# A change to a kernel

A Trainium2 kernel in Tile for eight cores. Each change is traced through the code before it is run; then its result is given, and at the end why.

## The inputs

From the reference program:

~~~python
D_MODEL = 1024
BATCH = 1
SEQ = 256
DEPTH = 1
N_HEADS_ATTN = 8
HEAD_DIM = 64
ATTN_WIDTH = N_HEADS_ATTN * HEAD_DIM
MOBA_BLOCK = 256
MOBA_TOPK = 3
Q_CHUNK = 32
ROPE_THETA = 500000.0
ROT_DIM = HEAD_DIM // 4
CONV_WIDTH = 512
CONV_K = 3
N_BRANCH = 2
IN_COLS = 3 * ATTN_WIDTH + 3 * CONV_WIDTH + N_BRANCH * D_MODEL
N_GROUPS = 4
EXPERTS_PER_GROUP = 8
N_EXPERTS = N_GROUPS * EXPERTS_PER_GROUP
TOPK_IN_GROUP = 2
D_EXPERT = 512
MOE_BLOCK = 128
N_MOD = 6
EPS = 1e-6
kernel_name = "hybrid_moba_shortconv_hmoe_block"
_drawn_inputs = setup_float32
def setup_float32(seed: int = 0) -> dict:
    key = jax.random.key(0)
    ks = jax.random.split(key, 24)
    L, D = DEPTH, D_MODEL
    f32 = jnp.float32
    nrm = lambda k, shape, s: jax.random.normal(k, shape, f32) * s
    return {
        "x": nrm(ks[0], (BATCH, SEQ, D), 1.0),
        "c": nrm(ks[1], (BATCH, D), 1.0),
        "w_ada": nrm(ks[2], (L, D, N_MOD * D), 0.5 * D ** -0.5),
        "b_ada": nrm(ks[3], (L, N_MOD * D), 0.02),
        "g_norm1": 1.0 + nrm(ks[4], (L, D), 0.02),
        "g_norm2": 1.0 + nrm(ks[5], (L, D), 0.02),
        "w_in": nrm(ks[6], (L, D, IN_COLS), D ** -0.5),
        "g_q": 1.0 + nrm(ks[7], (L, HEAD_DIM), 0.02),
        "g_k": 1.0 + nrm(ks[8], (L, HEAD_DIM), 0.02),
        "conv_w": nrm(ks[9], (L, CONV_K, CONV_WIDTH), CONV_K ** -0.5),
        "conv_b": nrm(ks[10], (L, CONV_WIDTH), 0.02),
        "w_pa": nrm(ks[11], (L, ATTN_WIDTH, D), ATTN_WIDTH ** -0.5),
        "w_pb": nrm(ks[12], (L, CONV_WIDTH, D), CONV_WIDTH ** -0.5),
        "w_o": nrm(ks[13], (L, D, D), D ** -0.5),
        "w_rg": nrm(ks[14], (L, D, N_GROUPS), D ** -0.5),
        "b_rg": nrm(ks[15], (L, N_GROUPS), 0.01),
        "w_re": nrm(ks[16], (L, D, N_EXPERTS), D ** -0.5),
        "b_re": nrm(ks[17], (L, N_EXPERTS), 0.01),
        "w1": nrm(ks[18], (L, N_EXPERTS, D, D_EXPERT), D ** -0.5),
        "w3": nrm(ks[19], (L, N_EXPERTS, D, D_EXPERT), D ** -0.5),
        "w2": nrm(ks[20], (L, N_EXPERTS, D_EXPERT, D), D_EXPERT ** -0.5),
    }
def setup_float32(seed=0):
    import zlib
    import numpy as np
    out = dict(_drawn_inputs(seed))
    spreads = {}
    factors = {'g_norm1': 5.427,
     'g_norm2': 27.151,
     'g_q': 64.0,
     'g_k': 64.0,
     'conv_b': 54.474,
     'b_rg': 200.0,
     'b_re': 64.0}
    for name, (base, spread) in spreads.items():
        noise = np.random.default_rng([zlib.crc32(name.encode()), seed]).standard_normal(out[name].shape)
        drawn = base * np.exp(spread * noise) if base else spread * noise
        out[name] = __import__('jax').numpy.asarray(drawn.astype(out[name].dtype))
    for name, factor in factors.items():
        out[name] = (out[name] * factor).astype(out[name].dtype)
    return out
def setup_inputs():
    return {k: jnp.asarray(v).astype(jnp.bfloat16) for k, v in setup_float32(0).items()}
~~~

## The kernel

This version passes the check below.

~~~python
import numpy as np
import concourse.bass as bass
import concourse.tile as tile
from concourse import mybir
ALL = ("core_a", "core_b", "hbm")
BF = mybir.dt.bfloat16
F16 = mybir.dt.float16
F32 = mybir.dt.float32
I32 = mybir.dt.int32
AF = mybir.ActivationFunctionType
ALU = mybir.AluOpType
AX = mybir.AxisListType
EPS = 1e-6
CAP = 32
PIECES = ((512, 256), (0, 512), (768, 256))
WIN = 6
ET = mybir.EngineType
ENGINES = (ET.Pool, ET.Activation, ET.PE, ET.DVE, ET.SP)
GROUPS = [list(range(8))]
def input_shard_spec():
    return {
        "w_ada": (None, None, ALL),
        "b_ada": (None, ALL),
        "conv_w": (None, None, ALL),
        "conv_b": (None, ALL),
        "w_pa": (None, None, ALL[1:]),
        "w_pb": (None, None, ALL[1:]),
        "w_o": (None, ALL[1:], None),
        "w_rg": (None, ALL, None),
        "w_re": (None, ALL, None),
        "w1": (None, ALL, None, None),
        "w3": (None, ALL, None, None),
        "w2": (None, ALL, None, None),
    }
def _const_tables():
    p = np.arange(128)
    pos = np.arange(256, dtype=np.float32)
    inv = (np.float32(500000.0) ** (-np.arange(0, 16, 2, dtype=np.float32) / np.float32(16))).astype(np.float32)
    ang = pos[:, None] * inv[None, :]
    cos, sin = np.cos(ang).astype(np.float32), np.sin(ang).astype(np.float32)
    both = np.concatenate([a.reshape(2, 128, 8).transpose(1, 0, 2).reshape(128, 16) for a in (cos, sin)], axis=1)
    return np.ascontiguousarray(both.astype(np.float32))
def kernel(tc, ins, outs):
    nc = tc.nc
    out = outs[0]
    pid = nc.partition_id()
    table = _const_tables()
    con_d = nc.inline_tensor(table, name="con_table")
    with (tc.sbuf_pool(name="sb", bufs=1) as sb, tc.psum_pool(name="ps", bufs=4) as ps,
          tc.psum_pool(name="ph", bufs=4) as ph):
        def T(shape, dt, name):
            return sb.tile(shape, dt, name=name)
        early = tc.sbuf_pool(name="early", bufs=1)
        early_p = early.__enter__()
        def TE(shape, dt, name):
            return early_p.tile(shape, dt, name=name)
        def P(shape, dt, name):
            return ps.tile(shape, dt, name=name, tag="bank")
        def PH(shape, dt, name):
            return ph.tile(shape, dt, name=name, tag="hold")
        class Ordered:
            def __init__(self, engine):
                self.engine = engine
            def __getattr__(self, name):
                f = getattr(self.engine, name)
                def call(*args, **kwargs):
                    i = f(*args, **kwargs)
                    self.last = tc.keep_in_program_order(i)
                    return i
                return call
        sp = Ordered(nc.sync)
        dma = sp.dma_start
        vec = Ordered(nc.vector)
        act = Ordered(nc.scalar)
        pool = nc.gpsimd
        pe = Ordered(nc.tensor)
        mm = pe.matmul
        tr = pe.transpose
        def after(i, j):
            tc.add_manual_dep(i.ins, j.ins.name,
                              mybir.DependencyInfo(mybir.DependencyClass.Sync, mybir.DependencyReason.DATA),
                              reason="order of loads")
        def mask(m, bits):
            vec.tensor_scalar(m.bitcast(I32), m.bitcast(I32), bits, None, op0=ALU.bitwise_and)
        act.preload_act_table_set("natural_log_exp_and_others")
        rows = T([14, 128], BF, "rows")
        rowsg = T([16, 128], BF, "rowsg")
        xt = TE([128, 2, 1024], BF, "xt")
        wada = TE([128, 8, 768], BF, "wada")
        wada_v = ins["w_ada"][0].rearrange("(k p) c -> p k c", p=128)
        win = TE([128, 8, 640], BF, "win")
        win_v = ins["w_in"][0].rearrange("(k p) c -> p k c", p=128)
        grow = T([1, 128], BF, "grow")
        crow = T([4, 128], BF, "crow")
        con = T([128, table.shape[1]], F32, "con")
        wro = T([128, 36], BF, "wro")
        wr = T([128, 8, 36], BF, "wr")
        def load_win64(j):
            return dma(out=win[:, :, 64 * j:64 * j + 64], in_=win_v[:, :, bass.ds(pid * 64 + 512 * j, 64)])
        def load_wada(i):
            return dma(out=wada[:, 2 * i:2 * i + 2, :], in_=wada_v[:, 2 * i:2 * i + 2, :])
        dma(out=xt[:, 0, :], in_=ins["x"][0, 0:128, :])
        dma(out=rows[0:8, :], in_=ins["c"][0].rearrange("(k p) -> k p", p=128))
        dma(out=xt[:, 1, :], in_=ins["x"][0, 128:256, :])
        dma(out=rows[8:14, :], in_=ins["b_ada"][0].rearrange("(k p) -> k p", p=128))
        load_wada(0)
        dma(out=rowsg[0:8, :], in_=ins["g_norm1"][0].rearrange("(k p) -> k p", p=128))
        load_wada(1)
        dma(out=rowsg[8:16, :], in_=ins["g_norm2"][0].rearrange("(k p) -> k p", p=128))
        load_wada(2)
        load_wada(3)
        dma(out=grow[:, 0:64], in_=ins["g_q"][0:1, :])
        dma(out=grow[:, 64:128], in_=ins["g_k"][0:1, :])
        for j in (1, 0, 2, 3, 5):
            load_win64(j)
        dma(out=wro[:, 0:4], in_=ins["w_rg"][0])
        dma(out=wro[:, 4:36], in_=ins["w_re"][0])
        dma(out=con[:], in_=con_d[:])
        dma(out=crow[0:3, 64:128], in_=ins["conv_w"][0])
        identf = T([128, 128], F32, "identf")
        identb = T([128, 128], BF, "identb")
        identh = T([128, 128], F16, "identh")
        idown = T([128, 16], BF, "idown")
        pool.memset(identf[:], 0.0)
        pool.affine_select(out=identf[:], in_=identf[:], compare_op=ALU.not_equal, fill=1.0, base=0,
                           pattern=[[-1, 128]], channel_multiplier=1)
        vec.tensor_copy(identb[:], identf[:])
        vec.tensor_copy(identh[:], identf[:])
        vec.tensor_copy(idown[:], identf[:, bass.ds(pid * 16, 16)])
        trib = T([128, 128], BF, "trib")
        pool.memset(trib[:], 0.0)
        pool.affine_select(out=trib[:], in_=trib[:], compare_op=ALU.is_ge, fill=-1e30, base=0,
                           pattern=[[-1, 128]], channel_multiplier=1)
        UO = T([128, 256], BF, "UO")
        pool.memset(UO[:], 1.0)
        pool.affine_select(out=UO[:, 0:128], in_=UO[:, 0:128], compare_op=ALU.is_ge, fill=0.0, base=0,
                           pattern=[[1, 128]], channel_multiplier=-1)
        onesb = T([128, 128], BF, "onesb")
        pool.memset(onesb[:], 1.0)
        ones1 = T([1, 128], F32, "ones1")
        pool.memset(ones1[:], 1.0)
        m49 = T([128, 1], F32, "m49")
        pool.memset(m49[:], float(-49 * np.log(2.0)))
        tiny = T([128, 1], F32, "tiny")
        pool.memset(tiny[:], 1e-30)
        onesf = T([128, 32], F32, "onesf")
        pool.memset(onesf[:], 1.0)
        epsc = T([128, 1], F32, "epsc")
        pool.memset(epsc[:], EPS)
        iota32 = T([128, 32], F32, "iota32")
        pool.iota(iota32[:], [[1, 32]], base=1, channel_multiplier=0, allow_small_or_imprecise_dtypes=True)
        rank1 = T([1, 1], I32, "rank1")
        vec.tensor_copy(rank1[:], iota32[0:1, bass.ds(pid, 1)])
        X = T([32, 32, 32], BF, "X")
        pool.tensor_copy(X[:], identf[0:32, 0:32].unsqueeze(2).to_broadcast([32, 32, 32]))
        u = T([128, 258], F32, "u")
        pool.memset(u[0:64, 0:2], 0.0)
        Wc = T([128, 8, 256], BF, "Wc")
        dense = T([128, 2, 128], F32, "dense")
        pool.memset(dense[:], 0.0)
        st = T([128, 5], F32, "st")
        pool.memset(st[:], 0.0)
        mod_s = T([128, 6], F32, "mod_s")
        mod = T([128, 8, 6], F32, "mod")
        yab = T([64, 8, 258], F16, "yab")
        YAB = T([128, 2064], F16, "YAB")
        YA = YAB[:, 0:1032].rearrange("p (q t) -> p q t", q=4)
        SM = T([5, 8], F32, "SM")
        PP = T([128, 4, 8, 128], F16, "PP")
        part = [PP[:, i] for i in range(2)]
        PR = [PP[:, 2 + i] for i in range(2)]
        FR = [T([128, 8, 128], F32, "FR%d" % i) for i in range(2)]
        h2t = T([32, 1024], BF, "h2t")
        x1t = T([32, 1024], BF, "x1t")
        cw = T([32, 36], F32, "cw")
        H2 = T([128, 2, 1024], BF, "H2")
        CW = T([128, 2, 36], F32, "CW")
        X1S = T([128, 2, 128], BF, "X1S")
        NP = range(len(PIECES))
        ys = [T([128, w], BF, "ys%d" % n) for n, (_, w) in enumerate(PIECES)]
        YR = [T([128, 8, w // 8], BF, "YR%d" % n) for n, (_, w) in enumerate(PIECES)]
        os_ = [T([128, 2, w // 8], BF, "os%d" % n) for n, (_, w) in enumerate(PIECES)]
        OA = [T([128, 2, 8, w // 8], BF, "OA%d" % n) for n, (_, w) in enumerate(PIECES)]
        H = slice(0, 64)
        with tc.collective(replica_groups=GROUPS,
                           shared_outs=[t[:] for t in (mod, wr, H2, CW, X1S, *FR, *YR, *OA)] + [YA, SM[:], *PR],
                           sems=17) as cc:
            s_mod, s_w, s_g, s_a, s_p0, s_p1, s_h, s_c, s_x0, s_x1, s_y0, s_y1, s_y2, s_o0, s_o1, s_o2, s_f = cc.sems
            bc = cc.remote_dma_broadcast_einops
            colp = P([128, 14], BF, "colp")
            tr(colp[:], rows[:], identb[0:14, 0:14])
            cols = T([128, 30], F32, "cols")
            vec.tensor_copy(cols[:, 0:14], colp[:])
            th = T([128, 8], F32, "th")
            act.activation(th[:], cols[:, 0:8], AF.Exp, scale=-1.0)
            vec.tensor_scalar(th[:], th[:], 1.0, None, op0=ALU.add)
            vec.reciprocal(th[:], th[:])
            sc = T([128, 8], F16, "sc")
            vec.tensor_mul(sc[:], cols[:, 0:8], th[:])
            ss = T([128, 2], F32, "ss")
            rst = T([128, 2], F32, "rst")
            xn = TE([128, 2, 1024], F16, "xn")
            tp = [PH([128, 4, 256], F16, "tp%d" % g) for g in range(2)]
            for t in range(2):
                act.activation(Wc[:, 0:4, :].rearrange("p a b -> p (a b)"), xt[:, t, :], AF.Square, accum_out=ss[:, t:t + 1])
                act.activation(rst[:, t:t + 1], ss[:, t:t + 1], AF.Ln, scale=1.0 / 1024, bias=epsc[:])
                act.activation(rst[:, t:t + 1], rst[:, t:t + 1], AF.Exp, scale=-0.5)
                vec.tensor_scalar(xn[:, t, :], xt[:, t, :], rst[:, t:t + 1], None, op0=ALU.mult)
            modp = P([128, 6], F32, "modp")
            def modp_mm(k):
                for i in range(6):
                    m = mm(modp[:, i:i + 1], lhsT=wada[:, k, 128 * i:128 * i + 128], rhs=sc[:, k:k + 1],
                           start=(k == 0 and i == 0), stop=(k == 7), skip_group_check=True)
                return m
            def x_tr(t):
                for k in range(8):
                    tr(tp[k // 4][:, k % 4, 128 * t:128 * t + 128], xn[:, t, 128 * k:128 * k + 128], identh[:])
            modp_mm(0)
            modp_mm(1)
            x_tr(0)
            modp_mm(2)
            modp_mm(3)
            x_tr(1)
            modp_mm(4)
            modp_mm(5)
            modp_mm(6)
            modp_mm(7)
            vec.tensor_add(mod_s[:], modp[:], cols[:, 8:14])
            i1 = bc(mod[:], mod_s[:], remote_sem=s_mod, repeat="R p f -> S p R f")
            iw = bc(wr[:], wro[:], remote_sem=s_w, repeat="R p f -> S p R f")
            load_win64(4)
            for i in range(2):
                dma(out=win[:, 4 * i:4 * i + 4, 384:640], in_=win_v[:, 4 * i:4 * i + 4, bass.ds(pid * 256 + 3072, 256)])
                if i == 0:
                    dma(out=crow[3:4, 64:128], in_=ins["conv_b"][0:1, :])
            wp = T([128, 4, 256], BF, "wp")
            loads, (rank,) = nc.values_load_multi_w_load_instructions(
                rank1[:], engines=(ET.SP,), min_val=1, max_val=8, skip_runtime_bounds_check_because="a core's index, only compared")
            for i in loads:
                tc.add_manual_dep(i.ins, sp.last.ins.name,
                                  mybir.DependencyInfo(mybir.DependencyClass.NoSync, mybir.DependencyReason.DATA),
                                  reason="in the order of the program")
            with tc.If(rank < 5) as cmp:
                dma(out=wp[:], in_=ins["w_pa"][0].rearrange("(p q) c -> p q c", q=4))
            with cmp.Else():
                dma(out=wp[:], in_=ins["w_pb"][0].rearrange("(p q) c -> p q c", q=4))
            wo = T([128, 2, 8, 128], BF, "wo")
            last = [dma(out=wo[:, i], in_=ins["w_o"][0, 128 * i:128 * i + 128].rearrange("p (k c) -> p k c", c=128)) for i in range(2)]
            brow = T([1, 36], BF, "brow")
            dma(out=brow[:, 0:4], in_=ins["b_rg"][0:1, :])
            dma(out=brow[:, 4:36], in_=ins["b_re"][0:1, :])
            def wload(out_, in_):
                i = dma(out=out_, in_=in_)
                if len(last) >= WIN:
                    after(i, last[-WIN])
                last.append(i)
            W1 = T([128, 4, 8, 512], BF, "W1")
            W3 = T([128, 4, 8, 512], BF, "W3")
            for (W, nm) in ((W1, "w1"), (W3, "w3")):
                for e in range(4):
                    v = ins[nm][0, e].rearrange("(k p) f -> p k f", p=128)
                    for i in range(8):
                        wload(W[:, e, i], v[:, i])
            cs4 = T([128, 2, 2, 2, 8], F32, "cs4")
            for i in range(2):
                pool.tensor_copy(cs4[:, i], con[:, 16 * i:16 * i + 16].rearrange("p (t d) -> p t d", t=2).unsqueeze(2)
                                 .to_broadcast([128, 2, 2, 8]))
            c4, s4 = (cs4[:, i].rearrange("p t a d -> p (t a d)") for i in range(2))
            jcol = T([128, 1], F32, "jcol")
            for q in range(4):
                pool.iota(jcol[32 * q:32 * q + 32], [[0, 1]], base=1, channel_multiplier=1, allow_small_or_imprecise_dtypes=True)
            xoT_p = P([128, 8, 32], F32, "xoT_p")
            for k in range(8):
                for h in range(2):
                    mm(xoT_p[:, k, 16 * h:16 * h + 16], lhsT=xt[:, h, 128 * k:128 * k + 128],
                       rhs=idown[:], start=(k == 0 and h == 0), stop=True, skip_group_check=True)
            xoT = T([128, 8, 32], F32, "xoT")
            act.copy(xoT[:], xoT_p[:])
            colg = P([128, 16], BF, "colg")
            tr(colg[:], rowsg[:], identb[0:16, 0:16])
            vec.tensor_copy(cols[:, 14:30], colg[:])
            grp = P([128, 128], F32, "grp")
            mm(grp[:], lhsT=onesb[0:1, :], rhs=grow[:], start=True, stop=True)
            grb = T([128, 2, 64], F32, "grb")
            act.copy(grb[:], grp[:].rearrange("p (a d) -> p a d", a=2))
            cc.wait_inc(s_mod, i1, acquire=[mod[:]])
            modf = mod[:].rearrange("p r f -> p (r f)")
            A1 = T([128, 8], F32, "A1")
            vec.scalar_tensor_tensor(A1[:], modf[:, 8:16], 1.0, cols[:, 14:22], op0=ALU.add, op1=ALU.mult)
            hT = TE([128, 8, 256], F16, "hT")
            KO = (0, 4, 1, 5, 2, 6, 3, 7)
            for k in KO:
                if k >= 4:
                    act.activation(hT[:, k, :], tp[k // 4][:, k % 4, :], AF.Identity, scale=A1[:, k:k + 1], bias=modf[:, k:k + 1])
                else:
                    vec.tensor_scalar(hT[:, k, :], tp[k // 4][:, k % 4, :], A1[:, k:k + 1], modf[:, k:k + 1],
                                      op0=ALU.mult, op1=ALU.add)
            vec.tensor_reduce(st[:, 4:5], modf[:, 16:24], axis=AX.X, op=ALU.max, apply_absolute_value=True)
            A2 = T([128, 8], F32, "A2")
            vec.scalar_tensor_tensor(A2[:], modf[:, 32:40], 1.0, cols[:, 22:30], op0=ALU.add, op1=ALU.mult)
            wrf = T([128, 8, 36], F32, "wrf")
            cc.wait_inc(s_w, iw, acquire=[wr[:]])
            pool.tensor_copy(wrf[:], wr[:])
            browf = T([1, 36], F32, "browf")
            pool.tensor_copy(browf[:], brow[:])
            shb = T([128, 8, 32], F32, "shb")
            pool.tensor_copy(shb[:], modf[:, 24:32].unsqueeze(2).to_broadcast([128, 8, 32]))
            qkvp = P([128, 2, 192], F32, "qkvp")
            for k in KO:
                for t in range(2):
                    mm(qkvp[:, t, :], lhsT=hT[:, k, 128 * t:128 * t + 128], rhs=win[:, k, 0:192],
                       start=(k == 0 and t == 0), stop=(k == 7), skip_group_check=True)
            cvx = PH([128, 2, 256], F32, "cvx")
            cvb = PH([128, 256], F32, "cvb")
            for k in range(8):
                for (a_, j) in ((0, 0), (1, 2)):
                    mm(cvx[H, a_, :], lhsT=win[:, k, 192 + 64 * j:256 + 64 * j], rhs=hT[:, k, :],
                       start=(k == 0 and a_ == 0), stop=(k == 7), skip_group_check=True)
            qk_ps = qkvp[:, :, 0:128].rearrange("p t (a d) -> p t a d", a=2)
            sq = T([128, 2, 2, 64], F32, "sq")
            act.activation(sq[:], qk_ps, AF.Square)
            qg = T([128, 2, 2, 64], F32, "qg")
            vec.tensor_mul(qg[:], qk_ps, grb[:].unsqueeze(1).to_broadcast([128, 2, 2, 64]))
            qss = T([128, 4], F32, "qss")
            vec.tensor_reduce(qss[:], sq[:].rearrange("p t a d -> p (t a) d"), axis=AX.X, op=ALU.add)
            scratch = Wc[:].rearrange("p a b -> p (a b)")
            act.activation(scratch[:, 0:128].rearrange("p (t d) -> p t d", t=2), qkvp[:, :, 128:192], AF.Square, scale=1.02, accum_out=st[:, 2:3])
            rq = T([128, 2, 2], F32, "rq")
            rqf = rq[:].rearrange("p t a -> p (t a)")
            act.activation(rqf, qss[:], AF.Ln, scale=1.0 / 64, bias=epsc[:])
            act.activation(rqf, rqf, AF.Exp, scale=-0.5)
            q16 = qg[:].rearrange("p t a d -> p (t a) d")[:, :, 0:16].rearrange("p f (h d) -> p f h d", h=2)
            ra = T([128, 4, 2, 8], F32, "ra")
            rb = T([128, 4, 2, 8], F32, "rb")
            c4v = c4.rearrange("p (f d) -> p f d", f=4).unsqueeze(2).to_broadcast([128, 4, 2, 8])
            s4v = s4.rearrange("p (f d) -> p f d", f=4).unsqueeze(2).to_broadcast([128, 4, 2, 8])
            vec.tensor_mul(ra[:], q16, c4v)
            vec.tensor_mul(rb[:], q16, s4v)
            vec.tensor_sub(q16[:, :, 0, :], ra[:, :, 0, :], rb[:, :, 1, :])
            vec.tensor_add(q16[:, :, 1, :], ra[:, :, 1, :], rb[:, :, 0, :])
            kr = T([128, 2, 64], F32, "kr")
            vec.tensor_mul(kr[:], qg[:, :, 1, :], rq[:, :, 1:2].to_broadcast([128, 2, 64]))
            rq8 = T([128, 2], F32, "rq8")
            vec.tensor_scalar(rq8[:], rq[:, :, 0], 0.125, None, op0=ALU.mult)
            xbs = T([128, 256], F32, "xbs")
            act.copy(xbs[H], cvx[H, 0, :])
            ccp = P([128, 4], BF, "ccp")
            tr(ccp[H, :], crow[:, 64:128], identb[0:4, 0:4])
            cc4 = T([128, 4], F32, "cc4")
            vec.tensor_copy(cc4[H], ccp[H])
            svp = P([1, 128], F32, "svp")
            tr(svp[:], st[:, 2:3], identf[:])
            svm = T([1, 1], F32, "svm")
            vec.tensor_reduce(svm[:], svp[:], axis=AX.X, op=ALU.max)
            qT_p = P([64, 256], F32, "qT_p")
            kT_p = P([64, 256], F32, "kT_p")
            for t in range(2):
                tr(qT_p[:, 128 * t:128 * t + 128], qg[:, t, 0, :], identf[:])
            for t in range(2):
                tr(kT_p[:, 128 * t:128 * t + 128], kr[:, t, :], identf[:])
            qT = T([64, 256], F32, "qT")
            kT = T([64, 256], F32, "kT")
            act.copy(qT[:], qT_p[:])
            vec.tensor_copy(kT[:], kT_p[:])
            rvp = P([128, 1], F32, "rvp")
            mm(rvp[:], lhsT=ones1[:], rhs=svm[:], start=True, stop=True)
            rv = T([128, 1], F32, "rv")
            act.activation(rv[:], rvp[:], AF.Ln, scale=2.0 ** -30, bias=tiny[:])
            act.activation(rv[:], rv[:], AF.Exp, scale=-0.5)
            mask(rv[:], 0x7F800000)
            vsc = T([64, 1], F32, "vsc")
            vec.reciprocal(vsc[:], rv[H])
            pool.tensor_copy(yab[:, 0:4, 256:258].bitcast(F32), vsc[:].unsqueeze(1).to_broadcast([64, 4, 1]))
            act.activation(scratch[:, 0:1024], wp[:].rearrange("p q c -> p (q c)"), AF.Square, scale=1.02 * 2.0 ** 8, accum_out=st[:, 0:1])
            scp = P([128, 3, 128], F32, "scp")
            mm(scp[:, 0, :], lhsT=identb[:], rhs=trib[:], start=True, stop=False, skip_group_check=True)
            mm(scp[:, 2, :], lhsT=identb[:], rhs=trib[:], start=False, stop=False, skip_group_check=True)
            mm(scp[:, 0, :], lhsT=qT[:, 0:128], rhs=kT[:, 0:128], start=False, stop=True, skip_group_check=True)
            mm(scp[:, 1:3, :], lhsT=qT[:, 128:256], rhs=kT[:], start=False, stop=True, skip_group_check=True)
            y0 = T([128, 256], F32, "y0")
            yb = T([128, 256], F32, "yb")
            vec.tensor_mul(u[H, 2:258], cvx[H, 1, :], xbs[H])
            for k in range(8):
                mm(cvb[H], lhsT=win[:, k, 256:320], rhs=hT[:, k, :], start=(k == 0), stop=(k == 7))
            gtp = PH([128, 2, 256], F32, "gtp")
            for j in (1, 0):
                for k in range(8):
                    mm(gtp[:, j, :], lhsT=win[:, k, 384 + 128 * j:512 + 128 * j], rhs=hT[:, k, :],
                       start=(k == 0 and j == 1), stop=(k == 7), skip_group_check=True)
            early.__exit__(None, None, None)
            late = tc.sbuf_pool(name="late", bufs=1, reuse_waits="tile")
            late_p = late.__enter__()
            W2 = late_p.tile([128, 4, 4, 1024], BF, name="W2")
            for (c0, cw_) in PIECES:
                for f2 in range(2):
                    for e in range(4):
                        v = ins["w2"][0, e].rearrange("(k p) f -> p k f", p=128)
                        for i in range(cw_ // 256):
                            wd = 2 // (cw_ // 256)
                            wload(W2[:, e, 2 * f2 + wd * i:2 * f2 + wd * i + wd, c0:c0 + cw_], v[:, 2 * f2 + wd * i:2 * f2 + wd * i + wd, c0:c0 + cw_])
            vsb = T([128, 2, 64], F16, "vsb")
            act.activation(vsb[:], qkvp[:, :, 128:192], AF.Copy, scale=rv[:])
            nmx = T([128, 2], F32, "nmx")
            vec.tensor_reduce(nmx[:, 0:1], scp[:, 0, :], axis=AX.X, op=ALU.max, negate=True)
            vec.tensor_reduce(nmx[:, 1:2], scp[:, 1:3, :].rearrange("p a k -> p (a k)"), axis=AX.X, op=ALU.max, negate=True)
            vec.tensor_mul(nmx[:], nmx[:], rq8[:])
            pex = T([128, 3, 128], F32, "pex")
            den = T([128, 2], F32, "den")
            pn = T([128, 3, 128], F16, "pn")
            act.activation(pex[:, 0, :], scp[:, 0, :], AF.Exp, scale=rq8[:, 0:1], bias=nmx[:, 0:1], accum_out=den[:, 0:1])
            act.activation(pex[:, 1:3, :], scp[:, 1:3, :], AF.Exp, scale=rq8[:, 1:2], bias=nmx[:, 1:2], accum_out=den[:, 1:2])
            act.activation(scratch, wo[:].rearrange("p b k c -> p (b k c)"), AF.Square, scale=1.02 * 2.0 ** 7.5, accum_out=st[:, 1:2])
            vec.tensor_scalar(y0[H], u[H, 2:258], cc4[H, 2:3], cc4[H, 3:4], op0=ALU.mult, op1=ALU.add)
            vec.scalar_tensor_tensor(y0[H], u[H, 1:257], cc4[H, 1:2], y0[H], op0=ALU.mult, op1=ALU.add)
            vec.scalar_tensor_tensor(y0[H], u[H, 0:256], cc4[H, 0:1], y0[H], op0=ALU.mult, op1=ALU.add)
            vec.reciprocal(den[:], den[:])
            vec.tensor_scalar(pn[:, 0, :], pex[:, 0, :], den[:, 0:1], None, op0=ALU.mult)
            vec.tensor_scalar(pn[:, 1:3, :], pex[:, 1:3, :], den[:, 1:2], None, op0=ALU.mult)
            vec.tensor_mul(yb[H], y0[H], cvb[H])
            vec.tensor_reduce(st[H, 3:4], yb[H], axis=AX.X, op=ALU.max, apply_absolute_value=True)
            ysc = T([64, 1], F32, "ysc")
            rsc = T([64, 1], F32, "rsc")
            vec.tensor_scalar(ysc[:], st[H, 3:4], 1e-30, None, op0=ALU.max)
            mask(ysc[:], 0x7F800000)
            vec.reciprocal(rsc[:], ysc[:])
            pool.tensor_copy(yab[:, 4:8, 256:258].bitcast(F32), ysc[:].unsqueeze(1).to_broadcast([64, 4, 1]))
            pool.tensor_mul(st[:, 3:5], st[:, 3:5], st[:, 3:5])
            pps = [PH([128, 2, 256], F32, "pp%d" % g) for g in range(4)]
            def keep_warm(n):
                for _ in range(n):
                    mm(pps[0][:], lhsT=wp[:, 0, 0:128], rhs=wp[:, 0:2, :], start=True, stop=True, skip_group_check=True)
            pT_p = P([128, 3, 128], F16, "pT_p")
            for b in range(3):
                tr(pT_p[:, b, :], pn[:, b, :], identh[:])
            pT = T([128, 3, 128], F16, "pT")
            vec.tensor_copy(pT[:], pT_p[:])
            vec.tensor_scalar(yab[:, 4, 0:256], yb[H], rsc[:], None, op0=ALU.mult)
            gt = T([128, 2, 256], F32, "gt")
            act.activation(gt[:], gtp[:], AF.Exp, scale=-1.0)
            act.activation(gt[:], gt[:], AF.Ln, bias=onesf[:, 0:1])
            act.activation(gt[:], gt[:], AF.Exp, scale=-1.0, bias=m49[:])
            pool.tensor_copy(yab[:, 5:8, 0:256], yab[:, 4:5, 0:256].to_broadcast([64, 3, 256]))
            keep_warm(2)
            stp = P([5, 128], F32, "stp")
            tr(stp[:], st[:], identf[:])
            smx = T([5, 1], F32, "smx")
            vec.tensor_reduce(smx[:], stp[:], axis=AX.X, op=ALU.max)
            ig = bc(SM[:], smx[:], remote_sem=s_g, repeat="R p f -> S p (R f)")
            for i in range(2):
                yap = P([64, 256], F32, "yap")
                mm(yap[:, 0:128], lhsT=vsb[:, 0, :], rhs=pT[:, 0, :], start=True, stop=True)
                mm(yap[:, 128:256], lhsT=vsb[:, 0, :], rhs=pT[:, 1, :], start=True, stop=False)
                mm(yap[:, 128:256], lhsT=vsb[:, 1, :], rhs=pT[:, 2, :], start=False, stop=True)
                (act.copy, vec.tensor_copy)[i](yab[:, 2 * i:2 * i + 2, 0:256], yap[:].unsqueeze(1).to_broadcast([64, 2, 256]))
            ia = bc(YA, yab[:], remote_sem=s_a, rearrange="R (p q) S f -> S (R p) q f", sizes={"q": 4})
            lbp = P([32, 36], F32, "lbp")
            for k in range(8):
                mm(lbp[:], lhsT=shb[:, k, :], rhs=wrf[:, k, :], start=(k == 0), stop=False)
            mm(lbp[:], lhsT=onesf[0:1, :], rhs=browf[:], start=False, stop=True)
            keep_warm(2)
            cc.wait_inc(s_g, ig, acquire=[SM[:]])
            gmx = T([5, 1], F32, "gmx")
            vec.tensor_reduce(gmx[:], SM[:], axis=AX.X, op=ALU.max)
            gm_ = P([128, 5], F32, "gm_")
            mm(gm_[:], lhsT=gmx[:].to_broadcast([5, 128]), rhs=identf[0:5, 0:5], start=True, stop=True)
            keep_warm(6)
            gmb = T([128, 5], F32, "gmb")
            vec.tensor_copy(gmb[:], gm_[:])
            sb2 = T([128, 2], F32, "sb2")
            vec.tensor_scalar(sb2[:, 0:1], gmb[:, 2:3], gmb[:, 3:4], gmb[:, 0:1], op0=ALU.add, op1=ALU.mult)
            vec.tensor_scalar(sb2[:, 1:2], sb2[:, 0:1], gmb[:, 1:2], gmb[:, 4:5], op0=ALU.mult, op1=ALU.mult)
            vec.tensor_scalar(sb2[:], sb2[:], 1e-30, None, op0=ALU.max)
            vec.tensor_scalar(sb2[:].bitcast(I32), sb2[:].bitcast(I32), 1, 0x7F800000, op0=ALU.logical_shift_right,
                              op1=ALU.bitwise_and)
            rb2 = T([128, 2], F32, "rb2")
            vec.reciprocal(rb2[:], sb2[:])
            cc.wait_inc(s_a, ia, acquire=[YA])
            wps = T([128, 4, 256], BF, "wps")
            for q in range(4):
                sc_q = YA[:, q, 256:258].bitcast(F32)
                if q >= 2:
                    vec.tensor_scalar(wps[:, q], wp[:, q], sc_q, None, op0=ALU.mult)
                else:
                    act.activation(wps[:, q], wp[:, q], AF.Copy, scale=sc_q)
            m16 = T([128, 2, 256], F16, "m16")
            for c2 in range(2):
                pa = P([128, 256], F32, "pa")
                for q in range(4):
                    mm(pa[:], lhsT=wps[:, q, 128 * c2:128 * c2 + 128], rhs=YA[:, q, 0:256], start=(q == 0), stop=(q == 3))
                vec.scalar_tensor_tensor(m16[:, c2], pa[:], rb2[:, 0:1], gt[:, c2], op0=ALU.mult, op1=ALU.mult)
            gs = T([128, 8], F32, "gs")
            vec.tensor_scalar(gs[:], modf[:, 16:24], sb2[:, 0:1], rb2[:, 1:2], op0=ALU.mult, op1=ALU.mult)
            xsc = T([128, 1], F32, "xsc")
            vec.tensor_scalar(xsc[:], sb2[:, 1:2], 2.0 ** 49, None, op0=ALU.mult)
            for c2 in range(2):
                for k in range(8):
                    mm(pps[k // 4 * 2 + k % 2][:, k // 2 % 2, :], lhsT=wo[:, c2, k, :], rhs=m16[:, c2], start=(c2 == 0 and k % 4 < 2),
                       stop=(c2 == 1), skip_group_check=True)
            ip = []
            for k in range(8):
                k4 = k % 4
                dst_ = part[k // 4][:, :, 32 * k4:32 * k4 + 32].rearrange("p s (h i) -> p s h i", h=2)
                src_ = pps[k // 4 * 2 + k % 2][:, k // 2 % 2, :].rearrange("p (h s i) -> p s h i", h=2, s=8)
                if k % 2 == 1:
                    act.activation(dst_, src_, AF.Copy, scale=gs[:, k:k + 1])
                else:
                    vec.tensor_scalar(dst_, src_, gs[:, k:k + 1], None, op0=ALU.mult)
                if k4 == 3:
                    ip.append(bc(PR[k // 4], part[k // 4], remote_sem=(s_p0, s_p1)[k // 4], rearrange="R p S f -> S p R f"))
            lb = T([32, 36], F32, "lb")
            act.copy(lb[:], lbp[:])
            wra = T([128, 8, 36], F32, "wra")
            vec.tensor_mul(wra[:], wrf[:], A2[:].unsqueeze(2).to_broadcast([128, 8, 36]))
            g2T_p = P([8, 128], F32, "g2T_p")
            tr(g2T_p[:], modf[:, 40:48], identf[:])
            g2T = T([8, 128], F32, "g2T")
            act.copy(g2T[:], g2T_p[:])
            g2r = T([128, 1024], F32, "g2r")
            for g in range(2):
                g2p = P([128, 512], F32, "g2p")
                for k4 in range(4):
                    mm(g2p[:, 128 * k4:128 * k4 + 128], lhsT=identf[0:8, 4 * g + k4:4 * g + k4 + 1].to_broadcast([8, 128]), rhs=g2T[:], start=True, stop=True)
                act.copy(g2r[:, 512 * g:512 * g + 512], g2p[:])
            x1 = T([128, 8, 32], F32, "x1")
            ub = T([128, 8, 32], BF, "ub")
            sq2 = T([128, 8, 32], F32, "sq2")
            s2p = P([32, 1], F32, "s2p")
            lgp = P([32, 36], F32, "lgp")
            h2p = PH([32, 1024], BF, "h2p")
            x1p = PH([32, 1024], BF, "x1p")
            x1b = T([128, 8, 32], BF, "x1b")
            for g in range(2):
                cc.wait_inc((s_p0, s_p1)[g], ip[g], acquire=[PR[g]])
                K = slice(4 * g, 4 * g + 4)
                r4 = T([128, 4, 128], F32, "r4_%d" % g)
                vec.tensor_add(r4[:], PR[g][:, 0:4], PR[g][:, 4:8])
                r2 = T([128, 2, 128], F32, "r2_%d" % g)
                vec.tensor_add(r2[:], r4[:, 0:2], r4[:, 2:4])
                r1 = T([128, 128], F32, "r1_%d" % g)
                vec.tensor_add(r1[:], r2[:, 0], r2[:, 1])
                vec.scalar_tensor_tensor(x1[:, K].rearrange("p k t -> p (k t)"), r1[:], xsc[:],
                                         xoT[:, K].rearrange("p k t -> p (k t)"), op0=ALU.mult, op1=ALU.add)
                act.activation(sq2[:, K], x1[:, K], AF.Square)
                vec.tensor_mul(ub[:, K], x1[:, K], A2[:, K].unsqueeze(2).to_broadcast([128, 4, 32]))
                for k in range(4 * g, 4 * g + 4):
                    mm(lgp[:], lhsT=x1[:, k, :], rhs=wra[:, k, :], start=(k == 0), stop=(k == 7))
                for k in range(4 * g, 4 * g + 4):
                    mm(s2p[:], lhsT=sq2[:, k, :], rhs=onesf[:, 0:1], start=(k == 0), stop=(k == 7))
                for k in range(4 * g, 4 * g + 4):
                    tr(h2p[:, 128 * k:128 * k + 128], ub[:, k, :], identb[:])
            rs2 = cw[:, 35:36]
            act.activation(rs2, s2p[:], AF.Ln, scale=1.0 / 1024, bias=epsc[0:32, :])
            act.activation(rs2, rs2, AF.Exp, scale=-0.5)
            lg = T([32, 36], F32, "lg")
            vec.scalar_tensor_tensor(lg[:], lgp[:], rs2, lb[:], op0=ALU.mult, op1=ALU.add)
            act.copy(h2t[:], h2p[:])
            ngm = T([32, 1], F32, "ngm")
            gm = T([32, 1], F32, "gm")
            vec.tensor_reduce(gm[:], lg[:, 0:4], axis=AX.X, op=ALU.max)
            vec.tensor_scalar(ngm[:], gm[:], -1.0, None, op0=ALU.mult)
            gmask = T([32, 4], F32, "gmask")
            vec.tensor_scalar(gmask[:], lg[:, 0:4], gm[:], -1e30, op0=ALU.is_lt, op1=ALU.mult)
            gex = T([32, 4], F32, "gex")
            act.activation(gex[:], lg[:, 0:4], AF.Exp, bias=ngm[:], accum_out=cw[:, 34:35])
            vec.tensor_add(cw[:, 0:32].rearrange("p (g e) -> p g e", g=4), lg[:, 4:36].rearrange("p (g e) -> p g e", g=4),
                           gmask[:].unsqueeze(2).to_broadcast([32, 4, 8]))
            top = T([32, 8], F32, "top")
            vec.max(out=top[:], in_=cw[:, 0:32])
            vec.tensor_copy(cw[:, 32:34], top[:, 0:2])
            ih = ic = 0
            hq = [slice(16 * h, 16 * h + 16) for h in range(2)]
            for h in range(2):
                ic += bc(CW[:, h, :], cw[hq[h], :], remote_sem=s_c, repeat="R p f -> S (R p) f")
            for h in range(2):
                ih += bc(H2[:, h, :], h2t[hq[h], :], remote_sem=s_h, repeat="R p f -> S (R p) f")
            act.copy(x1b[:], x1[:])
            for k in range(8):
                tr(x1p[:, 128 * k:128 * k + 128], x1b[:, k, :], identb[:])
            x1v = x1t[:].rearrange("p (s d) -> p s d", s=8)
            act.copy(x1v[:, :, 0:64], x1p[:, 0:512].rearrange("p (s d) -> p s d", s=8))
            act.copy(x1v[:, :, 64:128].rearrange("p s (a d) -> p s a d", a=2),
                     x1p[:, 512:1024].rearrange("p (a s d) -> p s a d", a=2, s=8))
            cc.wait_inc(s_c, ic, acquire=[CW[:]])
            mask = T([128, 2, 32], BF, "mask")
            vec.tensor_tensor(mask[:], CW[:, :, 0:32], CW[:, :, 33:34].to_broadcast([128, 2, 32]), op=ALU.is_ge)
            posp = P([128, 2, 32], F32, "posp")
            mm(posp[:], lhsT=UO[:, 0:128], rhs=mask[:], start=True, stop=False, skip_group_check=True)
            mm(posp[:, 1, :], lhsT=UO[:, 128:256], rhs=mask[:, 0, :], start=False, stop=True, skip_group_check=True)
            pTp = P([32, 256], F32, "pTp")
            mm(pTp[:], lhsT=mask[:, 0, :], rhs=UO[:], start=True, stop=False, skip_group_check=True)
            mm(pTp[:, 128:256], lhsT=mask[:, 1, :], rhs=UO[:, 0:128], start=False, stop=True, skip_group_check=True)
            mTp = P([32, 256], BF, "mTp")
            for h in range(2):
                tr(mTp[:, 128 * h:128 * h + 128], mask[:, h, :], identb[:])
            cnp = P([1, 32], F32, "cnp")
            for h in range(2):
                mm(cnp[:], lhsT=onesb[:, 0:1], rhs=mask[:, h, :], start=(h == 0), stop=(h == 1))
            posm = T([128, 2, 32], F32, "posm")
            vec.tensor_mul(posm[:], posp[:], mask[:])
            cnt = T([1, 1], mybir.dt.int32, "cnt")
            vec.tensor_reduce(cnt[:], cnp[:], axis=AX.X, op=ALU.max)
            sel = T([128, 8, 32], F16, "sel")
            for h in range(2):
                vec.tensor_tensor(sel[:, 4 * h:4 * h + 4, :], iota32[:].unsqueeze(1).to_broadcast([128, 4, 32]),
                                  posm[:, h, bass.ds(pid * 4, 4)].unsqueeze(2).to_broadcast([128, 4, 32]),
                                  op=ALU.is_equal)
            selr = T([128, 2, 128], F16, "selr")
            selv = sel[:].rearrange("p (h e) j -> p h (e j)", h=2)
            for h in range(2):
                vec.tensor_scalar(selr[:, h, :], selv[:, h, :], CW[:, h, 35:36], None, op0=ALU.mult)
            ex = T([128, 2, 32], F32, "ex")
            vec.tensor_tensor(ex[:], CW[:, :, 0:32], CW[:, :, 32:33].to_broadcast([128, 2, 32]), op=ALU.subtract)
            act.activation(ex[:], ex[:], AF.Exp)
            act.preload_act_table_set("silu_and_others")
            mT = T([32, 256], F32, "mT")
            vec.tensor_copy(mT[:], mTp[:])
            pmT = T([32, 256], BF, "pmT")
            vec.tensor_mul(pmT[:], pTp[:], mT[:])
            cc.wait_inc(s_h, ih, acquire=[H2[:]])
            xg = T([128, 8, 128], BF, "xg")
            xgp = [PH([128, 4, 128], F32, "xgp%d" % g) for g in range(2)]
            for k in range(8):
                for h in range(2):
                    mm(xgp[k // 4][:, k % 4, :], lhsT=H2[:, h, 128 * k:128 * k + 128], rhs=selr[:, h, :],
                       start=(h == 0), stop=(h == 1))
            before = {w.last.ins.engine: w.last for w in (vec, act, pe, sp)}
            loads, (over,) = nc.values_load_multi_w_load_instructions(
                cnt[:], engines=ENGINES, min_val=0, max_val=256,
                skip_runtime_bounds_check_because="a number of tokens, at most 256, only compared")
            for i in loads:
                if i.ins.engine in before:
                    tc.add_manual_dep(i.ins, before[i.ins.engine].ins.name,
                                      mybir.DependencyInfo(mybir.DependencyClass.NoSync, mybir.DependencyReason.DATA),
                                      reason="in the order of the program")
            for k in KO:
                if k >= 4:
                    act.activation(xg[:, k, :], xgp[k // 4][:, k % 4, :], AF.Identity, bias=modf[:, 24 + k:25 + k])
                else:
                    vec.tensor_scalar(xg[:, k, :], xgp[k // 4][:, k % 4, :], modf[:, 24 + k:25 + k], None, op0=ALU.add)
            vec.tensor_mul(ex[:], ex[:], mask[:])
            wsum = T([128, 2], F32, "wsum")
            vec.tensor_reduce(wsum[:], ex[:], axis=AX.X, op=ALU.add)
            vec.tensor_mul(wsum[:], wsum[:], CW[:, :, 34])
            vec.reciprocal(wsum[:], wsum[:])
            exo = T([128, 2, 4], F32, "exo")
            vec.tensor_mul(exo[:], ex[:, :, bass.ds(pid * 4, 4)], wsum[:].unsqueeze(2).to_broadcast([128, 2, 4]))
            selw = T([128, 8, 32], F16, "selw")
            vec.tensor_mul(selw[:], sel[:], exo[:].rearrange("p h e -> p (h e)").unsqueeze(2).to_broadcast([128, 8, 32]))
            selwv = selw[:].rearrange("p (h e) j -> p h (e j)", h=2)
            h1p = PH([128, 512], F32, "h1p")
            h3p = [PH([128, 256], F32, "h3p%d" % i) for i in range(2)]
            for k in KO:
                for e in range(4):
                    mm(h1p[32 * e:32 * e + 32, :], lhsT=xg[:, k, 32 * e:32 * e + 32], rhs=W1[:, e, k, :],
                       start=(k == 0), stop=(k == 7))
            wsp = P([128, 1], F32, "wsp")
            for h in range(2):
                mm(wsp[:], lhsT=selwv[:, h, :], rhs=onesb[:, 0:1], start=(h == 0), stop=(h == 1))
            wsl = T([128, 1], F32, "wsl")
            vec.tensor_copy(wsl[:], wsp[:])
            for g in range(4):
                bp = P([128, 2, 256], F32, "bp")
                for c2 in range(2):
                    c = 2 * g + c2
                    mm(bp[:, c2, :], lhsT=X[:, 4 * c:4 * c + 4, :].rearrange("q e j -> q (e j)"), rhs=pmT[:],
                       start=True, stop=True)
                vec.tensor_scalar(Wc[:, 2 * g:2 * g + 2, :], bp[:], jcol[:], None, op0=ALU.is_equal)
            sl = late_p.tile([128, 512], F32, name="sl")
            act.activation(sl[:], h1p[:], AF.Silu)
            hid = T([128, 512], BF, "hid")
            hdp = P([128, 4, 128], BF, "hdp")
            hidT = T([128, 4, 128], BF, "hidT")
            for f2 in range(2):
                F = slice(256 * f2, 256 * f2 + 256)
                for k in range(8):
                    for e in range(4):
                        mm(h3p[f2][32 * e:32 * e + 32, :], lhsT=xg[:, k, 32 * e:32 * e + 32], rhs=W3[:, e, k, F],
                           start=(k == 0), stop=(k == 7))
                vec.scalar_tensor_tensor(hid[:, F], sl[:, F], wsl[:], h3p[f2][:], op0=ALU.mult, op1=ALU.mult)
            for f2 in range(2):
                for f in (2 * f2, 2 * f2 + 1):
                    tr(hdp[:, f, :], hid[:, 128 * f:128 * f + 128], identb[:])
                act.copy(hidT[:, 2 * f2:2 * f2 + 2], hdp[:, 2 * f2:2 * f2 + 2])
            iy = {}
            s_y, s_o = (s_y0, s_y1, s_y2), (s_o0, s_o1, s_o2)
            def down(n, behind=None):
                c0, w = PIECES[n]
                yp = PH([128, w], F32, "yp%d" % n)
                for f in range(4):
                    for e in range(4):
                        mm(yp[32 * e:32 * e + 32, :], lhsT=hidT[:, f, 32 * e:32 * e + 32],
                           rhs=W2[:, e, f, c0:c0 + w], start=(f == 0), stop=(f == 3))
                vec.tensor_mul(ys[n][:], yp[:], g2r[:, c0:c0 + w])
                if behind is not None:
                    after(pool.tensor_copy(ys[n][:, 0:1], ys[n][:, 0:1]), behind)
                iy[n] = bc(YR[n][:], ys[n][:].rearrange("p (s d) -> p s d", s=8), remote_sem=s_y[n],
                           rearrange="R p S f -> S p R f")
            def combine(n):
                c0, w = PIECES[n]
                cc.wait_inc(s_y[n], iy[n], acquire=[YR[n][:]])
                io = 0
                for h in range(2):
                    mo = P([128, w // 8], F32, "mo")
                    for r in range(8):
                        mm(mo[:], lhsT=Wc[:, r, 128 * h:128 * h + 128], rhs=YR[n][:, r, :], start=(r == 0), stop=(r == 7))
                    vec.tensor_add(os_[n][:, h], mo[:], x1d[h][:, c0 // 8:(c0 + w) // 8])
                    io += bc(OA[n][:, h], os_[n][:, h], remote_sem=s_o[n], repeat="R p f -> S p R f")
                cc.wait_inc(s_o[n], io, acquire=[OA[n][:]])
                dma(out=out[0, :, c0:c0 + w].rearrange("(h p) d -> p h d", h=2),
                    in_=OA[n][:].rearrange("p h r d -> p h (r d)"))
            with tc.If(over > CAP):
                ov = T([128, 2, 4], F32, "ov")
                vec.scalar_tensor_tensor(ov[:], posm[:, :, bass.ds(pid * 4, 4)], float(CAP), exo[:], op0=ALU.is_gt, op1=ALU.mult)
                Hn = H2
                HT = YAB[:, 0:2048].bitcast(BF).rearrange("p (k t) -> p k t", k=8)
                accf = PP[:].rearrange("p a b c -> p (a b c)")[:, 0:4096].bitcast(F32)
                part = accf.rearrange("p (h s d) -> p h s d", h=2, s=8)
                for h in range(2):
                    vec.tensor_scalar(Hn[:, h, :], H2[:, h, :], CW[:, h, 35:36], None, op0=ALU.mult)
                for k in range(8):
                    tpf = P([128, 256], BF, "tpf")
                    for h in range(2):
                        tr(tpf[:, 128 * h:128 * h + 128], Hn[:, h, 128 * k:128 * k + 128], identb[:])
                    vec.tensor_scalar(HT[:, k, :], tpf[:], modf[:, 24 + k:25 + k], None, op0=ALU.add)
                vec.memset(accf, 0.0)
                vec.tensor_copy(hidT[:, 0, 0:1], hidT[:, 0, 0:1])
                hidf = xg[:].rearrange("p a b -> p (a b)")
                with tc.For_i(0, 4) as e:
                    with tc.For_i(0, 2) as h:
                        f1p = P([128, 512], F32, "f1p")
                        f3p = P([128, 512], F32, "f3p")
                        for (fp, W) in ((f1p, W1), (f3p, W3)):
                            for k in range(8):
                                mm(fp[:], lhsT=HT[:, k, bass.ds(h * 128, 128)], rhs=W[:, bass.ds(e, 1), k, :], start=(k == 0), stop=(k == 7))
                        act.activation(sl[:], f1p[:], AF.Silu)
                        vec.tensor_mul(hidf[:, 0:512], sl[:], f3p[:])
                        ftp = P([128, 4, 128], BF, "ftp")
                        for f in range(4):
                            tr(ftp[:, f, :], hidf[:, 128 * f:128 * f + 128], identb[:])
                        vec.tensor_copy(hidf[:, 512:1024], ftp[:].rearrange("p f t -> p (f t)"))
                        for c0 in (0, 512):
                            fy = P([128, 512], F32, "fy")
                            for f in range(4):
                                mm(fy[:], lhsT=hidf[:, 512 + 128 * f:640 + 128 * f], rhs=W2[:, bass.ds(e, 1), f, c0:c0 + 512],
                                   start=(f == 0), stop=(f == 3))
                            for (p0, w) in PIECES:
                                if c0 <= p0 < c0 + 512:
                                    acc = part[:, bass.ds(h, 1), :, p0 // 8:(p0 + w) // 8].rearrange("p h s d -> p (h s) d")
                                    vec.scalar_tensor_tensor(acc, fy[:, p0 - c0:p0 - c0 + w].rearrange("p (s d) -> p s d", s=8),
                                                             ov[:, bass.ds(h, 1), bass.ds(e, 1)].rearrange("p h e -> p (h e)"),
                                                             acc, op0=ALU.mult, op1=ALU.add)
                fi = 0
                for h in range(2):
                    for (c0, cw_) in PIECES:
                        acc = part[:, h, :, c0 // 8:(c0 + cw_) // 8]
                        vec.tensor_mul(acc, acc, g2r[:, c0:c0 + cw_].rearrange("p (s d) -> p s d", s=8))
                    fi += bc(FR[h][:], part[:, h], remote_sem=s_f, rearrange="R p S f -> S p R f")
                cc.wait_inc(s_f, fi, acquire=[FR[0][:], FR[1][:]])
                for h in range(2):
                    for r in range(1, 8):
                        vec.tensor_add(FR[h][:, 0], FR[h][:, 0], FR[h][:, r])
                    vec.tensor_copy(dense[:, h, :], FR[h][:, 0])
            def send_x1(h):
                return bc(X1S[:, h, :], x1t[hq[h], :], remote_sem=s_x[h], rearrange="R p (S d) -> S (R p) d")
            def add_x1(h, i):
                cc.wait_inc(s_x[h], i, acquire=[X1S[:, h, :]])
                x1d.append(T([128, 128], F32, "x1d%d" % h))
                pool.tensor_add(x1d[h][:], X1S[:, h, :], dense[:, h, :])
            x1d = []
            s_x = (s_x0, s_x1)
            ix = [send_x1(h) for h in range(2)]
            down(0, last[-6])
            for h in range(2):
                add_x1(h, ix[h])
            down(1)
            down(2)
            combine(0)
            combine(1)
            combine(2)
        late.__exit__(None, None, None)
~~~

## The check

Each version is built for the chip and then run in the instruction-level simulator with its race detector on. The run must end, and the outputs must be finite and agree with the reference within bounds. A version can fail by a data race, a semaphore race, a deadlock, NaN or inf, wrong values, a read of memory that it has not written, or a refusal by the build. The simulator fills memory that was never written with NaN and refuses most reads of bytes that still belong to an earlier tile. Tile gives a tile its slot at its first write; tiles of one tag take their slots in the order in which the code first writes them, while other ready work may be reordered; a deadlock over slots is found when the kernel is built.

## Change 1, to the kernel above

~~~diff
--- before.py
+++ after.py
@@ -168,7 +168,7 @@
         SM = T([5, 8], F32, "SM")
         PP = T([128, 4, 8, 128], F16, "PP")
         part = [PP[:, i] for i in range(2)]
-        PR = [PP[:, 2 + i] for i in range(2)]
+        PR = [PP[:, 2 + i, 0] for i in range(2)]
         FR = [T([128, 8, 128], F32, "FR%d" % i) for i in range(2)]
         h2t = T([32, 1024], BF, "h2t")
         x1t = T([32, 1024], BF, "x1t")
@@ -183,7 +183,7 @@
         OA = [T([128, 2, 8, w // 8], BF, "OA%d" % n) for n, (_, w) in enumerate(PIECES)]
         H = slice(0, 64)
         with tc.collective(replica_groups=GROUPS,
-                           shared_outs=[t[:] for t in (mod, wr, H2, CW, X1S, *FR, *YR, *OA)] + [YA, SM[:], *PR],
+                           shared_outs=[t[:] for t in (mod, wr, H2, CW, X1S, *FR, *YR, *OA)] + [YA, SM[:], *PR], shared_ins=part,
                            sems=17) as cc:
             s_mod, s_w, s_g, s_a, s_p0, s_p1, s_h, s_c, s_x0, s_x1, s_y0, s_y1, s_y2, s_o0, s_o1, s_o2, s_f = cc.sems
             bc = cc.remote_dma_broadcast_einops
@@ -490,8 +490,9 @@
                 vec.scalar_tensor_tensor(m16[:, c2], pa[:], rb2[:, 0:1], gt[:, c2], op0=ALU.mult, op1=ALU.mult)
             gs = T([128, 8], F32, "gs")
             vec.tensor_scalar(gs[:], modf[:, 16:24], sb2[:, 0:1], rb2[:, 1:2], op0=ALU.mult, op1=ALU.mult)
+            vec.tensor_scalar(gs[:], gs[:], 0.125, None, op0=ALU.mult)
             xsc = T([128, 1], F32, "xsc")
-            vec.tensor_scalar(xsc[:], sb2[:, 1:2], 2.0 ** 49, None, op0=ALU.mult)
+            vec.tensor_scalar(xsc[:], sb2[:, 1:2], 2.0 ** 52, None, op0=ALU.mult)
             for c2 in range(2):
                 for k in range(8):
                     mm(pps[k // 4 * 2 + k % 2][:, k // 2 % 2, :], lhsT=wo[:, c2, k, :], rhs=m16[:, c2], start=(c2 == 0 and k % 4 < 2),
@@ -506,7 +507,7 @@
                 else:
                     vec.tensor_scalar(dst_, src_, gs[:, k:k + 1], None, op0=ALU.mult)
                 if k4 == 3:
-                    ip.append(bc(PR[k // 4], part[k // 4], remote_sem=(s_p0, s_p1)[k // 4], rearrange="R p S f -> S p R f"))
+                    ip.append(bc(PR[k // 4], part[k // 4], remote_sem=(s_p0, s_p1)[k // 4], reduce="R p S f -> S p f", op=ALU.add))
             lb = T([32, 36], F32, "lb")
             act.copy(lb[:], lbp[:])
             wra = T([128, 8, 36], F32, "wra")
@@ -532,13 +533,7 @@
             for g in range(2):
                 cc.wait_inc((s_p0, s_p1)[g], ip[g], acquire=[PR[g]])
                 K = slice(4 * g, 4 * g + 4)
-                r4 = T([128, 4, 128], F32, "r4_%d" % g)
-                vec.tensor_add(r4[:], PR[g][:, 0:4], PR[g][:, 4:8])
-                r2 = T([128, 2, 128], F32, "r2_%d" % g)
-                vec.tensor_add(r2[:], r4[:, 0:2], r4[:, 2:4])
-                r1 = T([128, 128], F32, "r1_%d" % g)
-                vec.tensor_add(r1[:], r2[:, 0], r2[:, 1])
-                vec.scalar_tensor_tensor(x1[:, K].rearrange("p k t -> p (k t)"), r1[:], xsc[:],
+                vec.scalar_tensor_tensor(x1[:, K].rearrange("p k t -> p (k t)"), PR[g], xsc[:],
                                          xoT[:, K].rearrange("p k t -> p (k t)"), op0=ALU.mult, op1=ALU.add)
                 act.activation(sq2[:, K], x1[:, K], AF.Square)
                 vec.tensor_mul(ub[:, K], x1[:, K], A2[:, K].unsqueeze(2).to_broadcast([128, 4, 32]))
~~~

### Trace

1. The hunks, in order.
   - `PR` becomes `PP[:, 2 + i, 0]`: [128, 128] F16 instead of [128, 8, 128].
   - `tc.collective` gains `shared_ins=part`; `sems=17` is unchanged.
   - `gs` gets an in-place multiply by 0.125, and `xsc` uses 2^52 instead of 2^49.
   - The `bc` on `s_p0`/`s_p1` changes from `rearrange="R p S f -> S p R f"` to `reduce="R p S f -> S p f", op=ALU.add`.
   - The adds into `r4`, `r2` and `r1` go, with their tiles; `scalar_tensor_tensor` reads `PR[g]` directly. No PSUM tag or bank changes.

2. Layout of `PP`. It is [128, 4, 8, 128] F16, 4096 elements or 8192 bytes per partition. `part[0]` is elements 0..1023 and `part[1]` is 1024..2047. `PR[0]` is now 2048..2175 and `PR[1]` is 3072..3199. The four ranges are disjoint, so a reduction that reads `part[g]` and writes `PR[g]` does not overlap itself. Elements 2176..3071 and 3200..4095 lose their writer. The only later access to them is through `accf`, whose `vec.memset(accf, 0.0)` precedes its accumulation. No unwritten byte is read there.

3. Shapes of the reduction. `part[k // 4]` is p=128, S=8, f=128. Each core R contributes an S slice, and core S keeps p, f = [128, 128], which equals `PR[g]`. The write loop: k=0 fills columns 0..31 of `part[0]` for all eight S; k=3 fills 96..127, then k4 == 3 issues `ip[0]`; k=7 completes `part[1]` and issues `ip[1]`. All 128 columns are written by scalar or vector instructions before each call, and Tile orders the local call behind them.

4. Are the names at registration the right ones? `shared_ins=part` is evaluated while `part` is the two-entry list. The later `part = accf.rearrange(...)` inside `tc.If(over > CAP)` rebinds the name after both reductions are traced. The registered ranges therefore stay `PP[:, 0]` and `PP[:, 1]`.

5. Semaphores. `ip` still collects two results, with `s_p0` for g=0 and `s_p1` for g=1. `cc.wait_inc((s_p0, s_p1)[g], ip[g], acquire=[PR[g]])` waits on the amount returned by the call. No other call uses either semaphore, so no foreign increment can meet the wait. The removed block held no wait; the wait ahead of it remains.

6. Might a peer's `part` be read before it is ready, or simultaneous adds lose an update in `PR`? The Trainium skill, in its DMA page, warns that accumulating DMAs into the same bytes lose updates when unordered; it also lists a collective-compute unit that reduces two streams elementwise. The printed code hands sources over as `shared_ins` and gives one destination per core. How the helper performs the sum and hands over readiness is not printed. Nothing printed makes eight independent accumulating writes, so this yields no printed fault but leaves a real uncertainty.

7. Can a core overwrite `part` while a peer still reads it? The only later writer is `accf` in the overflow branch, which covers all 4096 F16 elements.
   - A peer's `x1` needs its waits on `s_p0` and `s_p1`, thus its finished reductions.
   - Its `h2t` is copied from `h2p`, transposes of `ub`, a product of `x1` for both g. It sends `h2t` on `s_h` afterwards.
   - The overwriting core passes `cc.wait_inc(s_h, ih, acquire=[H2[:]])` with arrivals from all eight before the branch, and its `Hn` multiply and memset follow on the vector queue.

   Thus each peer's read precedes its H2 send, which precedes the memset. Local `PR` reads feed `x1` earlier still. The ordering closes without depending on whether the branch is taken.

8. Scale. The result is `PR * xsc`. The factor 0.125 = 2^-3 enters `gs`, and 2^52 / 2^49 = 2^3 enters `xsc`, so the product is unchanged. `gs` has one other use, none outside the eight `part` writes; `xsc` is used only in the `x1` line. The new instruction reads and writes `gs` on the vector engine right after its producer, and Tile supplies the wait that the vector page requires for a same-engine read after write. Both `act` and `vec` copies read the later version.

9. Overflow of the F16 sum. `sb2`'s shifted exponent gives about sqrt(S) * 2^-63.5. The `gt` factor 2^-49 and the 2^8 on `wp` leave `m16` at about 2^6.5 times `pa` over its norm bound. A sum across 128 partitions adds at most about 2^7, giving roughly 2^13.5. The `wo` step adds up to 2^7 and removes 2^7.5, giving about 2^13 per part. Eight parts could reach 2^16, beyond 65504; with 0.125 the sum stays near 2^13. The prescale closes the infinity question.

10. Underflow and rounding. Typical parts are near 10^-2 or somewhat less, so after 0.125 near 10^-3. The smallest F16 normal is 6.1e-5, and subnormal spacing is 6e-8, so loss is near 10^-4 relative even for somewhat smaller values. Previously eight rounded F16 parts were summed in F32. Now the sum is also rounded to F16, about 2^-11 per rounding, a few times that if every add rounds. This reaches router logits, amplified by `g_norm2` of about 27: an error near 0.01 against logit gaps of several units. A flipped near-tie is possible but rare among 256 tokens.

11. Operand legality. `scalar_tensor_tensor` takes `PR[g]` [128, 128] F16 in SBUF, `xsc` [128, 1], `xoT` and an F32 output of 4*32 = 128 columns. All start on partition 0, so the two-input quadrant hazard does not arise. Mixed input dtypes are converted to F32 internally. Removing six F32 tiles frees space. Whether the helper admits an F16 add is not shown; the Trainium skill does not say it is barred.

12. Weighing. No certain fault appears in layout, semaphore, ordering or scale. The riskiest new access is the peers' reading of `part` for the reduction; against later overwriting it is closed by `cc.wait_inc(s_h, ih, acquire=[H2[:]])`, and against early reading it rests on `shared_ins=part`. Remaining doubts are the unseen reduction path, an objection to F16 adding, and a routing flip. The forecast is a pass.

Verdict before the run: it passes the check (chance of passing: 66 in 100).

### Result

The version failed with a data race.

~~~text
concourse.bass_interp.WorkerRaceCondition: Worker process crashed during simulation: 1 (exit code 1), 2 (exit code 1), 3 (exit code 1), 4 (exit code 1), 5 (exit code 1), 6 (exit code 1), 7 (exit code 1), 8 (exit code 1)
Worker 1 raised bass_rust.RaceCondition: Multi-core race on PP_194: prior op issued by core 0, current op issued by core 1 (detected on core 0)
READ(PP_194) without proper synchronization with prior op WRITE(PP_194) which is core 0 DVE instruction #66, but this READ is only synchronized with core 0 DVE instructions through #51.
Prior Instruction I-736 : DVE TensorScalarPtr wait:S[PE_88]>=199 out=[dt.float16@PP_194_set:[[4096, 128], [128, 8], [1, 32]]] in=[dt.float32@pp0_630_set:[[512, 128], [16, 8], [128, 2], [1, 16]], dt.float32@gs_715_set:[[8, 128], [1, 1]]] op0=AluOpType.mult reverse0=False op1=AluOpType.bypass reverse1=False apply_transpose=False is_tensor_scalar_addr=False is_scalar_tensor_tensor=False is_tensor_tensor_scan=False negate_second_output=False  layer=timed_kernel
Current Instruction I-740 :  PL RemoteDMABroadcastHostgenTriggerAnt wait:S[Activation_88]>=34 out=[dt.float16@PP_194_set+2048:[[4096, 128], [1, 128]]] in=[dt.float16@PP_194_set:[[4096, 128], [1, 1024]]] contiguous_bytes=256 remote_sem=105 remote_sem_name=collective_4_88 local_sem_update=SyncUpdate(sync_type='semaphore', id=131, ant_name='DMAHOSTGEN1_88', update_mode='sem-add-imm', update_value=16, update_reg=None) src_stride_d=256 src_stride_i=262144 src_stride_j=0 dst_stride_s=0 dst_stride_i=262144 dst_stride_j=0 dim_i=128 dim_j=1 dst_shared=False cce=1 cce_dtype=7 replica_group_size=8 port_p [cut]
Prior Instruction Traceback:
File "kernel.py", line 508, in kernel
vec.tensor_scalar(dst_, src_, gs[:, k:k + 1], None, op0=ALU.mult)
File "kernel.py", line 67, in call
i = f(*args, **kwargs)
~~~

## Trying a fix

Core 1's I-740, the `reduce=` call, reads core 0's `part[0]`. Core 0's DVE instruction #66, the `vec.tensor_scalar(dst_, ...)` write, is not ordered before it: the reader knows core 0's DVE only through #51. The printed wait, `S[Activation_88]>=34`, covers local writing; the message is cut at `port_p`. The change from `rearrange=` to `reduce=` turned a push into a pull from eight sources. Here `shared_ins=part` does not announce these writes of `part`, which come after the collective is opened, and `s_p0` counts reads after they happen. A repair must tell every core, before its pull, that all eight sources are complete. A small push made from a `vec.tensor_reduce` over all 128 columns follows the four DVE and scalar writes; its count must hold the pull through `PR[g]`. `part[1]` has the same gap, so both halves get one.

~~~diff
--- before.py
+++ after.py
@@ -170,4 +170,5 @@
         part = [PP[:, i] for i in range(2)]
         PR = [PP[:, 2 + i, 0] for i in range(2)]
+        RD = [T([5, 8], F32, "RD%d" % i) for i in range(2)]
         FR = [T([128, 8, 128], F32, "FR%d" % i) for i in range(2)]
         h2t = T([32, 1024], BF, "h2t")
@@ -184,7 +185,7 @@
         H = slice(0, 64)
         with tc.collective(replica_groups=GROUPS,
-                           shared_outs=[t[:] for t in (mod, wr, H2, CW, X1S, *FR, *YR, *OA)] + [YA, SM[:], *PR], shared_ins=part,
-                           sems=17) as cc:
-            s_mod, s_w, s_g, s_a, s_p0, s_p1, s_h, s_c, s_x0, s_x1, s_y0, s_y1, s_y2, s_o0, s_o1, s_o2, s_f = cc.sems
+                           shared_outs=[t[:] for t in (mod, wr, H2, CW, X1S, *FR, *YR, *OA, *RD)] + [YA, SM[:], *PR], shared_ins=part,
+                           sems=19) as cc:
+            s_mod, s_w, s_g, s_a, s_p0, s_p1, s_h, s_c, s_x0, s_x1, s_y0, s_y1, s_y2, s_o0, s_o1, s_o2, s_f, s_r0, s_r1 = cc.sems
             bc = cc.remote_dma_broadcast_einops
             colp = P([128, 14], BF, "colp")
@@ -508,5 +509,10 @@
                     vec.tensor_scalar(dst_, src_, gs[:, k:k + 1], None, op0=ALU.mult)
                 if k4 == 3:
-                    ip.append(bc(PR[k // 4], part[k // 4], remote_sem=(s_p0, s_p1)[k // 4], reduce="R p S f -> S p f", op=ALU.add))
+                    g = k // 4
+                    ready = T([5, 1], F32, "ready%d" % g)
+                    vec.tensor_reduce(ready[:], part[g][0:5, 0, :], axis=AX.X, op=ALU.max)
+                    ir = bc(RD[g][:], ready[:], remote_sem=(s_r0, s_r1)[g], repeat="R p f -> S p (R f)")
+                    cc.wait_inc((s_r0, s_r1)[g], ir, acquire=[RD[g][:], PR[g]])
+                    ip.append(bc(PR[g], part[g], remote_sem=(s_p0, s_p1)[g], reduce="R p S f -> S p f", op=ALU.add))
             lb = T([32, 36], F32, "lb")
             act.copy(lb[:], lbp[:])
~~~

Each ready value reads bytes of all four writes of its half, and every pull writes `PR[g]`, which the eight arrivals now guard, so each source is complete before it is read. New risks are 19 semaphores, two small shared tiles that nothing reads, and a cross-core stall if a pull were queued ahead of its ready push. The F16 sum and its effect on routing, hidden until now, remain the larger doubt. A pass is more likely than not. Chance of passing: 66 in 100.

The patched version passed the check.

The pass bears out the missing order: with a ready push and its wait ahead of each pull, the race is gone. The patch cures the fault and keeps the summing pull. Each pull now starts only after all eight cores' pushes, and two semaphores and two pushes are added. Naming `part[g]`, which the pull reads, in that `acquire=` would likely serve as well. No run tested one half alone, and the patched version was not run on a chip.

## Why change 1 failed

Settled rule: `reduce="R p S f -> S p f"` is a read of peers' sources. Before the change, `rearrange=` had each core push its own `part`, behind its own writes.

A chip could be harmed (not run): the message shows a remote read with no order after the write, so a faster core may pull old bytes. The Trainium skill's overview calls unsynchronised access to one memory by independent engines a real hazard.

The trace in hindsight. Step 6 asked the right question, "Might a peer's `part` be read before it is ready", and left it as a doubt. Step 12 then rested it on `shared_ins=part`, a declaration assumed to be a handshake. Step 3 had closed on "Tile orders the local call behind them", which covers only a core's own writes, although `shared_ins` and a `reduce` with a sum over R point to a read of peers' sources. Tracing what core 1 had received from core 0 before `bc` would likely have ended at the `yab` push, which precedes the writes of `part`. The patched version puts a push and a wait at exactly that point.

Step 5 matched counts without asking what they mean: with `reduce=` the slot counts all eight cores' reads of this core's source, 64. Step 7's "thus" does not follow, for the same reason: on a peer that slot counts the reads of the peer's source, not the peer's pull from the other cores' sources. What ties a peer's `x1` to its finished pull is that `x1` reads the `PR[g]` which the pull writes. Step 7 also has the core pass `cc.wait_inc(s_h, ih, acquire=[H2[:]])`, and step 12 credits that line, but the line holds no engine. The `Hn` multiply waits for the arrivals because it reads `H2`, and the memset stands behind it on the vector queue. Step 12's claim of no certain fault in ordering was false.

To carry over. For a `reduce=` broadcast, whether new or made from a push, check that every peer's last write of the source is ordered before this core's pull; the wait on its `remote_sem` counts reads of the source and comes too late for that.
